# A change to a kernel

A Trainium2 kernel in raw Bass. Each change is traced through the code before it is run; then its result is given, and at the end why.

## The inputs

From the reference program:

~~~python
D_MODEL = 2048
BATCH = 1
SEQ = 256
DEPTH = 1
GRID_W = 64
WIN_H = 8
WIN_W = 16
Q_BLOCK = 128
HEAD_DIM = 128
NA_WIDTH = D_MODEL // 2
NA_HEADS = NA_WIDTH // HEAD_DIM
SSM_WIDTH = D_MODEL // 4
SSM_CH = 16
SSM_GROUPS = SSM_WIDTH // SSM_CH
SSM_STATE = 64
MEM_WIDTH = D_MODEL // 4
MEM_HEADS = 4
MEM_HEAD_DIM = MEM_WIDTH // MEM_HEADS
N_MEM = 256
MIX_WIDTH = NA_WIDTH + SSM_WIDTH + MEM_WIDTH
IN_WIDTH = 3 * NA_WIDTH + SSM_WIDTH + MEM_WIDTH
D_FF = 4 * D_MODEL
EPS = 1e-6
DT_MIN = 1e-3
DT_MAX = 1e-1
LAM_RE_MAX = -1e-4
_first_inputs = first_inputs
_narrow_inputs = first_inputs
HEAD_DIM_2 = 64
GROUP_HEADS = 8
GROUP_WIDTH = GROUP_HEADS * HEAD_DIM_2
N_GROUPS = 4
MIX_WIDTH_2 = N_GROUPS * GROUP_WIDTH
D_FF_2 = 4 * D_MODEL
NEG_INF = -1e30
BIG = 1e9
MLA_Q_RANK = 384
MLA_KV_RANK = 128
MLA_NOPE = 64
MLA_ROPE = 32
MLA_V = HEAD_DIM_2
ROPE_THETA = 10000.0
NSA_KV_HEADS = 2
NSA_KV_WIDTH = NSA_KV_HEADS * HEAD_DIM_2
NSA_CMP_LEN = 32
NSA_CMP_STRIDE = 16
NSA_TOP_N = 8
def setup_inputs(seed=0):
    out = dict(first_inputs(seed))
    for name, value in second_inputs(seed + 1).items():
        if name != "x":
            out[name + "_2"] = value
    return out
def setup_inputs(seed=0):
    import zlib
    import numpy as np
    out = dict(_drawn_inputs(seed))
    spreads = {}
    factors = {'ssm_lam_re': 64.0,
     'b_glu': 3.181,
     'mla_q_norm_2': 8.0,
     'mla_kv_norm_2': 3.906,
     'fox_b_f_2': 23.344,
     'nsa_cmp_pos_2': 3.379,
     'swa_sinks_2': 8.0,
     'ssm_b_re': 3.49,
     'ssm_b_im': 3.377,
     'ssm_c_re': 3.415,
     'ssm_c_im': 3.537}
    for name, (base, spread) in spreads.items():
        noise = np.random.default_rng([zlib.crc32(name.encode()), seed]).standard_normal(out[name].shape)
        drawn = base * np.exp(spread * noise) if base else spread * noise
        out[name] = __import__('jax').numpy.asarray(drawn.astype(out[name].dtype))
    for name, factor in factors.items():
        out[name] = (out[name] * factor).astype(out[name].dtype)
    return out
~~~

## The kernel

This version passes the check below. Parts that the changes do not touch are left out, as marked.

~~~python
import concourse.bass as bass
from concourse import mybir
from contextlib import ExitStack
import numpy as np
S = 256
P = 128
TT = S // P
D = 2048
KT = D // P
DFF = 4 * D
FT = DFF // P
EPS = 1e-6
# ... lines 13 to 31 left out
SPLIT = 2
SLOT = 2048
HALF = SLOT // 2
# ... lines 35 to 39 left out
for _n, _w in GAINS:
    GCOL[_n] = sum(w for n, w in GAINS if n in GCOL)
NG = sum(w for _, w in GAINS)
STREAM = [("memk", 4, True, 1), ("memv", 4, True, 1), ("u", 4, False, 1)]
STREAM += [(g, 4, False, 1) for g in ("q0", "k0", "qm")]
STREAM += [("q1", 4, True, 1), ("k1", 4, True, 1), ("glu", 1, False, 1), ("v0", 4, True, 1), ("v1", 4, True, 1), ("wout1", 16, True, 0), ("ff1_1", 64, True, 16), ("ff2_1", 64, True, 0)]
STREAM += [("mla_c", 4, True, 0), ("small", 2, True, 0), ("nk", 4, True, 0), ("uqa", 1, False, 0), ("uqb", 1, False, 0),
           ("nv", 4, True, 0), ("ukv", 1, False, 0), ("cmpk", 1, False, 0), ("cmpv", 1, False, 0), ("nq", 4, True, 0),
           ("sq", 4, True, 0), ("fq", 4, True, 0), ("fk", 4, True, 0), ("fva", 2, True, 0), ("fvb", 2, True, 0),
           ("wout2", 16, True, 0), ("ff1_2", 64, True, 16), ("ff2_2", 64, True, 0)]
SLOT0 = {n: sum(x[1] for x in STREAM[:i]) for i, (n, *_) in enumerate(STREAM)}
SPLIT0 = {n: sum(x[1] for x in STREAM[:i] if x[2]) for i, (n, *_) in enumerate(STREAM)}
ACC0 = {n: sum(x[3] for x in STREAM[:i]) for i, (n, *_) in enumerate(STREAM)}
SPLIT_OF = {}
for _n, _k, _s, _ in STREAM:
    for _j in range(_k if _s else 0):
        SPLIT_OF[SLOT0[_n] + _j] = SPLIT0[_n] + _j
# ... lines 57 to 95 left out
class Marks:
    def __init__(self, eng, sem, book):
        self.eng, self.sem, self.book, self.n = eng, sem, book, 0
    def did(self, ins, *name):
        ins.then_inc(self.sem, 1)
# ... lines 101 to 103 left out
    def own(self):
        self.eng.wait_ge(self.sem, self.n)
def program(nc, A, out, seen, book):
# ... lines 107 to 111 left out
    with ctx:
        def sem(name):
            return ctx.enter_context(nc.semaphore(name))
        def place(name, a, cols, dt=f32):
            return nc.alloc_sbuf_tensor_at(name, [P, cols], dt, offset=16512 + 4 * a)[:, :]
        def over(name, a, cols):
            return place(name, a, cols, mybir.dt.float32r)
# ... lines 119 to 124 stand in the diff
        mixh_t = over("mem_high", 28672, KT * S)
        region = place("region", 32768, 18784)
        ident, ones, gains = place("ident", 51552, P), place("ones", 51680, S), place("gains", 51936, NG)
        rinv, st = place("rinv", 52120, 4 * S), place("small_stats", 53144, 40)
# ... lines 129 to 148 left out
        bbarE, cdE = tiles(place("x_behind", 22528, 2048), 0, 16, P), R(16640, 64, 32)
# ... lines 150 to 153 left out
        angle = [tuple(tiles(scratch, 6144 + 1024 * b + 512 * i, 4, HT) for i in range(2)) for b in range(2)]
        same_step = mix_t[:, 2048 - 256:2048].rearrange("p (i c) -> p i c", c=32)
        rotated = [tuple(R(4096 + 512 * i, 4, HT) for i in range(4)),
# ... lines 157 to 164 left out
        pair_x = [tuple(xs_t[:, 1024 * b + 512 * i:1024 * b + 512 * i + 512] for i in range(2)) for b in range(2)]
# ... lines 166 to 168 left out
        sums_w = {n: (t[:, 1792:3328], t13_low, t[:, 3328:3840]) for n, t in (("ff2_1", mixh_t), ("ff2_2", xres_over))}
        sums_x = {n: (t[:, 0:896], t[:, 896:1792]) for n, t in (("ff2_1", mixh_t), ("ff2_2", xres_over))}
        sums_at = [(rinv, place("sums", 22528, 1024)), (region[:, 16384:17408], region[:, 17408:18432])]
# ... lines 172 to 213 left out
        pe_done, act_done, dve_done, pool_done = sem("pe_done"), sem("act_done"), sem("dve_done"), sem("pool_done")
        slot_loaded = [sem(f"slot{i}_loaded") for i in range(RING)]
        rounded = sem("rounded")
        split_ready = sem("split_ready")
        split_used = sem("split_used")
        acc_freed = sem("acc_freed")
        half_done = sem("half_done")
        hidden_low, hidden_ready = sem("hidden_low"), sem("hidden_ready")
        half0_loaded, quarter_loaded = sem("half0_loaded"), sem("quarter_loaded")
        quarter_rounded, quarter_ready = sem("quarter_rounded"), sem("quarter_ready")
        mem_first = sem("mem_first_tiles_loaded")
        gains_loaded, ident_loaded = sem("gains_loaded"), sem("ident_loaded")
        mem_loaded, x_loaded = [sem(f"mem{c}_loaded") for c in range(4)], sem("x_loaded")
        ssm_loaded, na_loaded = sem("ssm_loaded"), sem("na_loaded")
        blk2_loaded, t5_in, t5_out, t5_loaded = sem("blk2_loaded"), sem("t5_in"), sem("t5_out"), sem("t5_loaded")
        out_written = sem("out_written")
# ... lines 230 to 248 left out
        def wait_piece(eng, product, t, c):
# ... lines 250 to 253 left out
            else:
                eng.wait_ge(split_used, SPLIT0[product] + SLOTS[product])
# ... lines 256 to 263 left out
        def unit(qs, ks, bias, scale, v, mix_tile, base, hd, probs, probTs, nkeys=S, sink=None, gate=None,
                 extra=None, first=True, last=True):
# ... lines 266 to 280 left out
        def duo(heads, q, k, scale, v, outs, biases=None, sink=False, gate=None, extra=False, nkeys=S):
            return dict(heads=heads, q=[q(h) for h in heads], k=[k(h) for h in heads], scale=scale, v=v, outs=outs,
# ... lines 283 to 350 left out
        for g, j in WOVEN_SLOTS:
            TICKS[g, j] = list(range(TAIL0, TAIL0 + WOVEN[g][j]))
            TAIL0 += WOVEN[g][j]
        DONE_BY = {"fq": "sq", "fk": "fq", "fva": "fk", "fvb": "fva"}
        BODY = 8
# ... lines 356 to 362 stand in the diff
        HIDDEN_OF = {"ff2_1": 0, "ff2_2": FT // 4}
        def plain_count(h, r):
# ... lines 365 to 370 stand in the diff
            return hid_f[:, 512 * r + a:512 * r + a + width]
        def scratch_of(h, r):
            return sums_at[1 if (h, r) == (0, SUMMED[0]) else 0]
        def ring_slot(n):
            return ring[:, (n % RING) * SLOT:(n % RING + 1) * SLOT]
        def split_slot(t, k):
            return t[:, (k % SPLIT) * SLOT:(k % SPLIT + 1) * SLOT]
# ... lines 378 to 382 left out
        def _(sp):
            state = {"n": 0}
            def load(src, cols=SLOT):
                n = state["n"]
                if n >= RING:
                    if n - RING in SPLIT_OF:
                        sp.wait_ge(split_ready, 2 * (SPLIT_OF[n - RING] + 1))
                    else:
                        sp.wait_ge(pe_done, at("slot", n - RING))
                dst = ring_slot(n)[:, 0:cols]
# ... lines 393 to 401 left out
            def up(name, w):
                for j in range(BODY):
                    load(rows(w, 512 * (j // 4), 512, SK * (j % 4)))
                n0, k0 = SLOT0[name], SPLIT0[name]
                with sp.Fori(1, FF1_ITERS) as i:
                    for j in range(BODY):
                        sp.wait_ge(split_ready, i * (2 * BODY) + 2 * (k0 + j - RING + 1))
                        kt0 = SK * (j % 4)
                        src = w[kt0 * P:(kt0 + SK) * P, bass.ds(i * 1024 + 512 * (j // 4), 512)]
                        sp.dma_start(ring_slot(n0 + j).rearrange("p (k c) -> p k c", k=SK),
                                     src.rearrange("(k p) c -> p k c", p=P)).then_inc(slot_loaded[(n0 + j) % RING], 16)
                state["n"] = n0 + BODY * FF1_ITERS
            def down(name, w):
                for j in range(BODY):
                    load(rows(w, 0, 1024, 2 * j, 2))
                n0, k0 = SLOT0[name], SPLIT0[name]
                for lo, hi, back, c0 in ((1, FF2_ITERS // 2, 0, 0), (FF2_ITERS // 2, FF2_ITERS, DFF, 1024)):
                    with sp.Fori(lo, hi) as i:
                        for j in range(BODY):
                            sp.wait_ge(split_ready, i * (2 * BODY) + 2 * (k0 + j - RING + 1))
                            src = w[bass.ds(i * (2 * BODY * P) + (2 * P * j - back), 2 * P), c0:c0 + 1024]
                            sp.dma_start(ring_slot(n0 + j).rearrange("p (k c) -> p k c", k=2),
                                         src.rearrange("(k p) c -> p k c", p=P)).then_inc(slot_loaded[(n0 + j) % RING], 16)
                state["n"] = n0 + BODY * FF2_ITERS
            w = A["w_mem_kv"]
            sp.dma_start(ring_slot(0)[:, 0:512], w[0:P, 0:512]).then_inc(quarter_loaded, 16)
            sp.dma_start(mem_f[:, 0:2], A["memT"][:, 0:2]).then_inc(mem_first, 16)
            sp.dma_start(ring_slot(0)[:, 512:1024], w[P:2 * P, 0:512]).then_inc(half0_loaded, 16)
            sp.dma_start(mem_f[:, 2:4], A["memT"][:, 2:4]).then_inc(mem_loaded[0], 16)
            sp.dma_start(ring_slot(0)[:, SLOT // 2:SLOT].rearrange("p (k c) -> p k c", k=2), rows(w, 0, 512, 2, 2)).then_inc(slot_loaded[0], 16)
            state["n"] += 1
            for c in range(1, 4):
                sp.dma_start(mem_f[:, 4 * c:4 * c + 4], A["memT"][:, 4 * c:4 * c + 4]).then_inc(mem_loaded[c], 16)
                load(rows(w, 0, 512, SK * c))
            sp.dma_start(xres[:, :, :], A["xT"]).then_inc(x_loaded, 16)
            load(rows(w, 512, 512, 0))
            sp.dma_start(rinv[:, S:S + 96], A["ssm_p"]).then_inc(ssm_loaded, 16)
            sp.dma_start(bd, A["ssm_b"]).then_inc(ssm_loaded, 16)
            load(rows(w, 512, 512, SK))
            sp.dma_start(cd, A["ssm_c"]).then_inc(ssm_loaded, 16)
            sp.dma_start(iota, A["iota"]).then_inc(ssm_loaded, 16)
            for c in range(2, 4):
                load(rows(w, 512, 512, SK * c))
            w = A["w_in"]
            for c0 in (3072, 0, 1024, 3584, 512, 1536):
                group(w, c0)
            load(rows(A["w_glu"], 0, 512, 0))
            for c0 in (2048, 2560):
                group(w, c0)
            for c0 in (0, D // 2):
                for a in (8, 10):
                    load(rows(A["w_out"], c0, D // 2, a, 2))
            for kt in (*range(12, 16), *range(0, 4)):
                load(A["w_out"][P * kt:P * kt + P, :])
            sp.wait_ge(dve_done, at("scaled", U1 - 1))
            sp.dma_start(xres[:, :, :], A["xT"]).then_inc(x_loaded, 16)
            for kt in range(4, 8):
                load(A["w_out"][P * kt:P * kt + P, :])
            up("ff1_1", A["w_ff1"])
            down("ff2_1", A["w_ff2"])
            w = A["w_in_2"]
# ... lines 463 to 466 left out
            sp.dma_start(region[:, 10240:10784], A["block2"][:, 0:544]).then_inc(blk2_loaded, 16)
            sp.dma_start(region[:, 10784:10880], A["block2"][:, 1056:1152]).then_inc(blk2_loaded, 16)
            sp.dma_start(mix_t[:, 1024:1536], A["block2"][:, 544:1056]).then_inc(blk2_loaded, 16)
            sp.dma_start(mix_t[:, 3328:3584], A["cmp_w2"]).then_inc(blk2_loaded, 16)
            sp.dma_start(mix_t[:, 3584:3648], A["cmp_pos"]).then_inc(blk2_loaded, 16)
            group(w, 2560)
            for j in range(2):
                load(rows(A["w_uq"], 384 * j, 384, 0, 3), 3 * 384)
            group(w, 3072, 384)
            load(A["w_ukv"], 1024)
            for j in range(2):
                load(A["cmp_w1"][j])
# ... lines 479 to 483 left out
            for c0 in (0, D // 2):
                for a in (0, 2):
                    load(rows(A["w_out_2"], c0, D // 2, a, 2))
            for kt in (*range(8, 16), *range(4, 8)):
                load(A["w_out_2"][P * kt:P * kt + P, :])
            up("ff1_2", A["w_up_2"])
            down("ff2_2", A["w_down_2"])
# ... lines 491 to 493 left out
                else:
                    sp.wait_ge(dve_done, at("final", "out", t, c))
                r = slice(P * t, P * t + P)
                sp.dma_start(out[:, 4 * c:4 * c + 4, r], xn[:, 4 * c:4 * c + 4, r]).then_inc(out_written, 16)
            sp.wait_ge(out_written, len(OUT_ORDER) * 16)
# ... lines 499 to 504 stand in the diff
        TURN_AFTER = 0
        BU_AFTER = {2 + PERIOD * i: i for i in range(CHUNKS)}
        Y_AFTER = {**{11 + PERIOD * i: i for i in range(CHUNKS - 2)}, 49: CHUNKS - 2, 58: CHUNKS - 1}
        UNITS_AFTER = {70 + 4 * i: i for i in range(11)}
        GLU_AFTER, SSM_SUM_AFTER, MEM_SUM_AFTER = 79, 98, 103
        @block.tensor
        def _(pe):
            m = Marks(pe, pe_done, book)
            state = {"n": 0}
            def take():
# ... lines 515 to 517 left out
                return n, ring_slot(n)
# ... lines 519 to 562 left out
            def group3(name, norm_name, h, l, form="wide", width=512, sk=SK, after=None):
                acc_free(name)
                cols = width // P
                for j in range(KT // sk):
                    k = SPLIT_OF[SLOT0[name] + j]
                    wh, wl = (split_slot(t, k)[:, 0:sk * width].rearrange("p (k c) -> p k c", k=sk) for t in (wh_t, wl_t))
                    for q in range(sk):
# ... lines 570 to 574 left out
                        elif name == "memk" and kt == 1:
                            pe.wait_ge(split_ready, 1)
                        elif q % (sk // 2) == 0:
                            pe.wait_ge(split_ready, 2 * k + 1 + q // (sk // 2))
# ... lines 579 to 584 left out
            def split_group(name, form="wide", between=None):
                acc_free(name)
                for j in range(KT // SK):
                    k = SPLIT_OF[SLOT0[name] + j]
                    state["n"] += 1
                    if name == "q1":
                        pe.wait_ge(dve_done, at("x", "low", j))
                    wh, wl = (split_slot(t, k).rearrange("p (k c) -> p k c", k=SK) for t in (wh_t, wl_t))
                    for q in range(SK):
                        kt = SK * j + q
                        if q % (SK // 2) == 0:
                            pe.wait_ge(split_ready, 2 * k + 1 + q // (SK // 2))
# ... lines 597 to 613 left out
            def up(name, norm_name, product, scaled_by=None, between=None):
                k0, a0 = SPLIT0[name], ACC0[name]
# ... lines 616 to 619 left out
                def low(g, w, kt):
# ... lines 621 to 624 left out
                def body(i, first=False):
                    if first:
                        first_columns(product, scaled_by)
                    for j in range(BODY):
# ... lines 629 to 631 left out
                        pe.wait_ge(split_ready, i * (2 * BODY) + 2 * k + (1 if first and j < 4 else 2))
                        wh, wl = (split_slot(t, k).rearrange("p (k c) -> p k c", k=SK) for t in (wh_t, wl_t))
                        for q in range(SK):
                            kt = SK * (j % 4) + q
                            if first and j < 4 and q == SK // 2:
                                pe.wait_ge(split_ready, 2 * k + 2)
# ... lines 638 to 651 left out
                            if first and j < 4:
                                last = low(g, wl[:, q], kt)
                        if not (first and j < 4):
                            for q in range(SK):
                                last = low(g, wl[:, q], SK * (j % 4) + q)
# ... lines 657 to 664 left out
            def down(name):
                k0, a0 = SPLIT0[name], ACC0[name]
                th, t13_low, t2_low = sums_w[name]
                sh, sl = sums_x[name]
                def plain(h, r, banks=(0, 1, 2, 3)):
                    n, k = plain_count(h, r), k0 + PAIRS * h + r
                    x_high, x_low = pair_x[n % 2]
                    wh, wl = split_slot(wh_t, k0 + n), split_slot(wl_t, k0 + n)
# ... lines 673 to 678 stand in the diff
                        t, o = b // 2, ps[:, 4 + b, :]
                        if (h, r) == (1, 0):
                            pe.wait_ge(dve_done, at(name, "kept", b))
                        for q in range(2):
                            x, c = slice(256 * q + P * t, 256 * q + P * t + P), slice(1024 * q + 512 * (b % 2), 1024 * q + 512 * (b % 2) + 512)
# ... lines 684 to 686 left out
                        if r == PAIRS - 1 and b < 3:
# ... lines 688 to 690 left out
                def summed(h, r):
                    k, s = k0 + PAIRS * h + r, SUMMED0[name] + summed_count(h, r)
                    def product(bank, x, wh, wl, c, d=None):
                        x, o, d = slice(P * x, P * x + P), ps[:, bank, :], c if d is None else d
                        c, d = slice(512 * c, 512 * c + 512), slice(512 * d, 512 * d + 512)
                        begin = r == SUMMED[0] and bank < 4
# ... lines 697 to 699 left out
                    if (h, r) == (0, SUMMED[0]):
                        pe.wait_ge(acc_freed, a0)
                    elif r == SUMMED[0]:
                        pe.wait_ge(dve_done, at(name, "combined", 1))
                    pe.wait_ge(sums_ready, 3 * s + 2)
                    pe.wait_ge(split_ready, 2 * k + 1)
# ... lines 706 to 710 left out
                    pe.wait_ge(split_ready, 2 * k + 2)
# ... lines 712 to 714 left out
                for h in range(2):
                    crossed = PAIRS - 2 if (name, h) == ("ff2_2", 1) else PAIRS
                    for r in range(crossed):
                        if r in SUMMED:
# ... lines 719 to 721 left out
                    for banks in ((0, 1, 2), (3,)):
                        for r in range(crossed, PAIRS):
                            plain(h, r, banks)
                state["n"] += 2 * PAIRS
            def token_sum(name, sq):
# ... lines 727 to 729 left out
                m.did(last, name, "sum")
# ... lines 731 to 881 left out
            def left_half(k, n, pos, first):
                pe.wait_ge(split_ready, 2 * k + n + 1)
# ... lines 884 to 888 left out
            def first_rows(k, order, free, between):
                for i, t in enumerate(order):
                    pe.wait_ge(*free[t])
                    for n in range(2):
                        if i == 0:
                            pe.wait_ge(split_ready, 2 * k + n + 1)
# ... lines 895 to 901 left out
            def right_halves(k, pos, first, before=()):
                pe.wait_ge(split_ready, 2 * k + 2)
# ... lines 904 to 913 left out
            def full_rows(name, norm_name):
                for j in range(4, 2 * BODY):
                    k = SPLIT0[name] + j
                    pe.wait_ge(dve_done, at(norm_name, "out", j // 4))
                    pe.wait_ge(split_ready, 2 * k + 2)
# ... lines 919 to 1057 left out
            def dense(name, form="wide", width=512, sk=SK, after=None):
# ... lines 1059 to 1063 left out
                for j in range(KT // sk):
                    k = SPLIT_OF[SLOT0[name] + j]
                    wh, wl = (split_slot(t, k)[:, 0:sk * width].rearrange("p (k c) -> p k c", k=sk) for t in (wh_t, wl_t))
                    for q in range(sk):
                        kt = sk * j + q
                        if q % (sk // 2) == 0:
                            pe.wait_ge(split_ready, 2 * k + 1 + q // (sk // 2))
# ... lines 1071 to 1221 left out
        def _(act):
# ... lines 1223 to 1275 left out
            def half_rows(name, product, scale=None):
# ... lines 1277 to 1279 left out
                act.wait_ge(split_used, SPLIT0[product] + SLOTS[product])
                m.did(nc.scalar.activation(ytok[:, 1, RIGHT], half_rows_ps(product, 1, True), ACT.Copy,
                                           scale=1.0 if scale is None else scale[:, 1:2]), name, "rows_a")
            def round_slot(name, j, i=0, cols=SLOT):
                n, k = SLOT0[name] + j, SPLIT0[name] + j
                act.wait_ge(slot_loaded[n % RING], i * (16 * BODY // RING) + 16 * (n // RING + 1))
                if k >= SPLIT:
                    act.wait_ge(split_used, i * BODY + (k - SPLIT + 1))
                for h in range(2):
                    r = slice(cols // 2 * h, cols // 2 * (h + 1))
                    nc.scalar.activation(split_slot(wh_t, k)[:, r], ring_slot(n)[:, r], ACT.Copy).then_inc(rounded, 1)
            def round_part(name, j, h):
                n, k = SLOT0[name] + j, SPLIT0[name] + j
                act.wait_ge(slot_loaded[n % RING], 16 * (n // RING + 1))
                if k >= SPLIT:
                    act.wait_ge(split_used, k - SPLIT + 1)
                r = slice(SLOT // 2 * h, SLOT // 2 * (h + 1))
                nc.scalar.activation(split_slot(wh_t, k)[:, r], ring_slot(n)[:, r], ACT.Copy).then_inc(rounded, 1)
# ... lines 1298 to 1314 left out
            def evac_hidden(name, g, i=0):
                act.wait_ge(split_used, i * BODY + (SPLIT0[name] + 4 * (g + 1)))
# ... lines 1317 to 1332 left out
            def final_left(t):
                act.wait_ge(chunk_ready, PLAIN0["ff2_2"] + plain_count(1, 29))
# ... lines 1335 to 1340 left out
            def final_root(t):
                v = var[:, t:t + 1]
                act.wait_ge(dve_done, at("final", "rec", t))
                m.did(nc.scalar.activation(v, v, ACT.Sqrt, scale=float(D)), "final", "root", t)
                m.own()
                for c in (1, 3):
                    y = ytok[:, t, 512 * c:512 * c + 512]
                    m.did(nc.scalar.activation(y, y, ACT.Copy, scale=v), "final", "row", t, c)
            def final_out(t, c):
                act.wait_ge(pe_done, at("final", "turned", t, c))
                for k in range(4):
                    m.did(nc.scalar.activation(xn[:, 4 * c + k, P * t:P * t + P], turned_bank(t, c)[:, k], ACT.Copy,
                                               scale=gain("final", 4 * c + k)), "final", "out", t, c)
# ... lines 1354 to 1368 left out
            def plain(name, h, r):
                n, k, c = SLOT0[name] + PAIRS * h + r, SPLIT0[name] + plain_count(h, r), plain_count(h, r)
                if h == 0:
                    act.wait_ge(hidden_ready, HIDDEN_OF[name] + r // 2 + 1)
                act.wait_ge(split_used, SPLIT0[name] + (slot_before(c - 2, PLAIN) + 1 if c >= 2 else c - 1))
                act.wait_ge(gains_loaded, 16)
                nc.scalar.activation(pair_x[c % 2][0], pair_of(r), ACT.Copy).then_inc(chunk_rounded, 1)
                act.wait_ge(slot_loaded[n % RING], 16 * (n // RING + 1))
# ... lines 1377 to 1382 stand in the diff
                sums_a, sums_b = scratch_of(h, r)
                th, sh = sums_w[name][0], sums_x[name][0]
                if h == 0:
                    act.wait_ge(hidden_ready, HIDDEN_OF[name] + r // 2 + 1)
                if c:
                    act.wait_ge(quad_used, s)
                else:
                    act.wait_ge(split_used, SPLIT0[name])
# ... lines 1391 to 1394 left out
                for half_ in range(2):
                    a = slice(SLOT // 2 * half_, SLOT // 2 * (half_ + 1))
                    nc.scalar.activation(quad_high[:, a], w[:, a], ACT.Copy).then_inc(rounded, 1)
                if c:
                    act.wait_ge(split_used, SPLIT0[name] + slot_before(c - 1, SUMMED) + 1)
# ... lines 1400 to 1402 left out
            def first_product(name, passes):
                act.wait_ge(split_used, SPLIT0[name] + PAIRS * (passes - 1) + SUMMED[-1] + 1)
                act.wait_ge(t5_out, 16)
                if (name, passes) == ("ff2_2", 2):
# ... lines 1407 to 1409 left out
            def down(name, pending, between=None, home_done=None):
                for h in range(2):
                    for r in range(PAIRS):
                        if r in SUMMED:
# ... lines 1414 to 1418 left out
                        if (h, r) == (1, PAIRS // 2) and between is not None:
                            between()
                        if (h, r) in ((1, PAIRS - 4), (1, PAIRS - 3)) and home_done is not None:
                            home_done(r - (PAIRS - 4))
                        if r == PAIRS - 3:
                            first_product(name, h + 1)
            def home_row(name, t):
                act.wait_ge(dve_done, at("ff2_1", "kept", 3))
                act.wait_ge(chunk_ready, PLAIN0["ff2_1"] + plain_count(1, 25))
# ... lines 1428 to 1457 left out
            def round_half(name, j, h):
                n, k = SLOT0[name] + j, SPLIT0[name] + j
                if h == 0:
                    act.wait_ge(slot_loaded[n % RING], 16 * (n // RING + 1))
                    act.wait_ge(split_used, k - SPLIT + 1)
                r = slice(HALF * h, HALF * (h + 1))
                nc.scalar.activation(split_slot(wh_t, k)[:, r], ring_slot(n)[:, r], ACT.Copy).then_inc(rounded, 1)
# ... lines 1465 to 1500 left out
            act.dma_start(gains[:, :], A["gains"]).then_inc(gains_loaded, 16)
            act.dma_start(ident[:, :], A["ident"]).then_inc(ident_loaded, 16)
# ... lines 1503 to 1509 left out
            for c in range(4):
                for half in range(2):
                    if (c, half) == (0, 0):
                        act.wait_ge(quarter_loaded, 16)
                        nc.scalar.activation(wh_t[:, 0:512], ring[:, 0:512], ACT.Copy).then_inc(quarter_rounded, 1)
                        mem_high(c, half)
                        act.wait_ge(half0_loaded, 16)
                        nc.scalar.activation(wh_t[:, 512:1024], ring[:, 512:1024], ACT.Copy).then_inc(rounded, 1)
# ... lines 1518 to 1575 left out
            def na_loads():
                act.wait_ge(dve_done, at("x", "out"))
                act.wait_ge(dve_done, at("cd_stepped"))
                act.dma_start(na_mask, A["na_mask"]).then_inc(na_loaded, 16)
# ... lines 1580 to 1671 left out
            act.wait_ge(split_used, SPLIT0["v1"] + 2)
# ... lines 1673 to 1695 left out
            act.dma_start(hot, A["t5"][:, 0:512]).then_inc(t5_in, 16)
            act.dma_start(rel[0:BUCKETS], A["rel"]).then_inc(t5_in, 16)
            act.dma_start(t5mask, A["t5"][:, 512:1024]).then_inc(t5_in, 16)
# ... lines 1699 to 1788 left out
            for (g, j), (nxt, q) in zip(WOVEN_SLOTS, AHEAD):
                ticks = TICKS[g, j]
                for c, p in enumerate(ticks):
# ... lines 1792 to 1810 left out
                    if p == FOX0 + 2:
                        m.own()
                        m.did(nc.scalar.activation(xo[:, 8:12], mix[:, 12:16], ACT.Square), "window", "sq", 1)
                        act.wait_ge(split_used, SPLIT0["fvb"] + 1)
# ... lines 1815 to 1837 left out
            down("ff2_2", lambda: evac_hidden("ff1_2", 1, FF1_ITERS - 1))
# ... lines 1839 to 1849 left out
        def _(pool):
# ... lines 1851 to 1855 left out
            for i in range(CHUNKS):
# ... lines 1857 to 1859 left out
                m.did(nc.gpsimd.tensor_scalar(whole, whole, MAGIC, MAGIC, ALU.add, ALU.subtract))
# ... lines 1861 to 1864 left out
                m.did(nc.gpsimd.tensor_tensor(turns, turns, whole, ALU.subtract))
# ... lines 1866 to 1869 left out
            pool.wait_ge(na_loaded, 16 * 17)
            for h in range(NA_HEADS):
                m.did(nc.gpsimd.tensor_tensor(na_bias[:, h], na_bias[:, h], na_mask, ALU.add), "na_masked")
            def gather(name, c, sq, a):
                pool.wait_ge(act_done, at(name, "sq", c))
# ... lines 1875 to 1883 stand in the diff
            m.did(nc.gpsimd.tensor_tensor(mla_sq[:, 0], mla_sq[:, 0], mla_sq[:, 2], ALU.add), "mlan", "gathered", 0)
# ... lines 1885 to 1890 stand in the diff
            V = nc.vector
            def tt(o, a, b, op, *name):
                m.did(V.tensor_tensor(o, a, b, op), *name)
            def fold(name, sq, cs=(1, 2, 3)):
                for c in cs:
# ... lines 1896 to 1904 left out
            def token_factor(name):
                dve.wait_ge(pe_done, at(name, "sum"))
# ... lines 1907 to 1941 left out
            def rows(name, product, scale=None):
                if scale is None:
# ... lines 1944 to 1946 left out
                dve.wait_ge(split_used, SPLIT0[product] + SLOTS[product])
                if scale is None:
                    ins = V.tensor_copy(ytok[:, 1, LEFT], half_rows_ps(product, 1, False))
                else:
                    ins = V.tensor_scalar(ytok[:, 1, LEFT], rows_ps(1)[:, LEFT], scale[:, 1:2], None, ALU.mult)
                m.did(ins, name, "rows")
            def wait_bank(name, passes, b):
                if b < 3:
                    dve.wait_ge(bank_done, BANK0[name] + 3 * (passes - 1) + b + 1)
                else:
                    dve.wait_ge(split_used, SPLIT0[name] + PAIRS * passes)
            def combine(name, passes):
# ... lines 1959 to 1964 left out
                tt(h22, ps[:, 1, :], h21, ALU.subtract)
                tt(h12, ps[:, 1, :], h12, ALU.subtract, name, "combined", passes)
# ... lines 1967 to 1971 left out
            def whole(name, t, c):
                b = 2 * t + c - 2
                wait_bank("ff2_1", 2, b)
# ... lines 1975 to 1987 left out
            def final_left(t):
                dve.wait_ge(chunk_rounded, PLAIN0["ff2_2"] + plain_count(1, 29))
                dve.wait_ge(chunk_ready, PLAIN0["ff2_2"] + plain_count(1, 29))
# ... lines 1991 to 1999 left out
            def final_whole(t, c):
                b = 2 * t + c - 2
                wait_bank("ff2_2", 2, b)
# ... lines 2003 to 2035 left out
            def moments(name, dims, bank=4):
                dve.wait_ge(pe_done, at(name, "sum"))
# ... lines 2038 to 2045 left out
            def moment(name, row, d, got):
                dve.wait_ge(pe_done, at(name, "sum"))
# ... lines 2048 to 2059 left out
            def part_low(name, product, c):
# ... lines 2061 to 2063 left out
                tt(xl[:, r], mix[:, a:a + 4], xh[:, r].bitcast(f32), ALU.subtract, name, "out", c)
            def low_gained(name, t, after):
                dve.wait_ge(act_done, at(name, "high", t))
                m.did(V.scalar_tensor_tensor(xl[:, t], xres[:, t], gain(name, t), xh[:, t].bitcast(f32),
                                             ALU.mult, ALU.subtract), name, "out", t)
# ... lines 2069 to 2072 left out
            def slot_half(name, j, h, i=0, cols=SLOT):
                n, k = SLOT0[name] + j, SPLIT0[name] + j
                dve.wait_ge(rounded, i * (2 * BODY) + (2 * k + h + 1))
                r = slice(cols // 2 * h, cols // 2 * (h + 1))
                V.tensor_tensor(split_slot(wl_t, k)[:, r], ring_slot(n)[:, r], split_slot(wh_t, k)[:, r].bitcast(f32),
                                ALU.subtract).then_inc(split_ready, 1)
            def low(name, j, i=0, cols=SLOT):
                for h in range(2):
                    slot_half(name, j, h, i, cols)
            def norm_split(name, src, full, h, l, groups, col=None):
                dve.wait_ge(act_done, at(name, "rinv"))
                m.own()
                def lows(c):
                    dve.wait_ge(act_done, at(name, "high", c))
                    r = slice(4 * c, 4 * c + 4)
                    tt(l[:, r], full[:, r], h[:, r].bitcast(f32), ALU.subtract, name, "out", c)
# ... lines 2089 to 2100 left out
            def up(name, norm_name, between=None):
# ... lines 2102 to 2111 left out
                def body(i, first=False):
                    for j in range(4 if first else 0, BODY):
                        low(name, j, i)
# ... lines 2115 to 2133 left out
            def down(name, up_ends, home_done=None, ahead=None):
                sh, sl = sums_x[name]
                th, t13_low, t2_low = sums_w[name]
                def plain(h, r):
                    n, k, c = SLOT0[name] + PAIRS * h + r, SPLIT0[name] + plain_count(h, r), plain_count(h, r)
# ... lines 2139 to 2149 stand in the diff
                    t1, t2, t13 = sums_a[:, 0:512], sums_b[:, 0:512], sums_a.rearrange("p (b c) -> p b c", c=512)
                    s1, s2, s4 = sums_b[:, 512:640], sums_b[:, 768:896], sums_b[:, 896:1024]
                    s13 = sums_b[:, 512:768].rearrange("p (b c) -> p b c", c=P)
                    x = pair_of(r).rearrange("p (b c) -> p b c", c=P)
                    if h == 0:
                        dve.wait_ge(hidden_ready, HIDDEN_OF[name] + r // 2 + 1)
                    if (h, r) == (0, SUMMED[0]):
                        dve.wait_ge(t5_out, 16)
                    elif (h, r) == (0, SUMMED[1]):
                        dve.wait_ge(split_used, SPLIT0[name])
                    c = summed_count(h, r)
                    if c:
                        dve.wait_ge(split_ready, 2 * (SPLIT0[name] + slot_before(c - 1, SUMMED) + 1))
                    V.tensor_tensor(s13, x[:, 0:2], x[:, 2::-2], ALU.subtract).then_inc(sums_made, 1)
# ... lines 2164 to 2166 left out
                    V.tensor_tensor(s2, s1, x[:, 1], ALU.subtract).then_inc(sums_made, 1)
# ... lines 2168 to 2173 left out
                def summed(h, r):
                    n, k, s = SLOT0[name] + PAIRS * h + r, SPLIT0[name] + PAIRS * h + r, SUMMED0[name] + summed_count(h, r)
                    sums_a, sums_b = scratch_of(h, r)
                    dve.wait_ge(sums_rounded, 4 * s + 1)
                    V.tensor_tensor(sl[:, 0:384], pair_of(r, P, 384), sh[:, 0:384].bitcast(f32), ALU.subtract).then_inc(sums_ready, 1)
                    dve.wait_ge(rounded, 2 * k + 2)
                    V.tensor_tensor(quad_low, ring_slot(n), quad_high.bitcast(f32), ALU.subtract).then_inc(split_ready, 1)
                    dve.wait_ge(sums_rounded, 4 * s + 2)
                    V.tensor_tensor(sl[:, 384:896], sums_b[:, 512:1024], sh[:, 384:896].bitcast(f32), ALU.subtract).then_inc(sums_ready, 1)
                    dve.wait_ge(sums_rounded, 4 * s + 3)
                    V.tensor_tensor(t13_low, sums_a, th[:, 0:1024].bitcast(f32), ALU.subtract).then_inc(sums_ready, 1)
                    dve.wait_ge(sums_rounded, 4 * s + 4)
                    V.tensor_tensor(t2_low, sums_b[:, 0:512], th[:, 1024:1536].bitcast(f32), ALU.subtract).then_inc(split_ready, 1)
                last_summed, last_squared = up_ends
                for h in range(2):
                    for r in range(PAIRS):
                        if (h, r) in ((1, PAIRS - 3), (1, PAIRS - 2)) and home_done is not None:
                            home_done(r - (PAIRS - 3))
                        if r == PAIRS - 2:
                            combine(name, h + 1)
                        if (h, r) == (1, PAIRS - 1) and ahead is not None:
                            for t in range(TT):
                                ahead(t)
                        if r == 0:
                            sums(h, SUMMED[0])
                            if h:
                                keep(name, 0)
                        elif r + 1 in SUMMED[1:]:
                            sums(h, r + 1)
                        if r in SUMMED:
# ... lines 2204 to 2234 left out
                    ins = V.tensor_scalar(e, scores_ps(i, S), x["scale"], None, ALU.mult)
                else:
                    ins = V.scalar_tensor_tensor(e, scores_ps(i, S), x["scale"], x["bias"], ALU.mult, ALU.add)
# ... lines 2238 to 2254 left out
            def low_half(name, j, h):
                n, k = SLOT0[name] + j, SPLIT0[name] + j
                dve.wait_ge(rounded, 2 * k + h + 1)
                r = slice(HALF * h, HALF * (h + 1))
                V.tensor_tensor(split_slot(wl_t, k)[:, r], ring_slot(n)[:, r], split_slot(wh_t, k)[:, r].bitcast(f32),
                                ALU.subtract).then_inc(split_ready, 1)
# ... lines 2261 to 2274 left out
                        ins = V.scalar_tensor_tensor(by_t(prob2[:, r, a, 0:TT * n]), by_t(ps[:, 4 + a, 0:TT * n]), x["scale"],
                                                     near(h, slice(CMP_LEN - 1, S, CMP_STRIDE)), ALU.mult, ALU.add)
# ... lines 2277 to 2336 left out
            for c in range(4):
                for half in range(2):
                    if (c, half) == (0, 0):
                        dve.wait_ge(quarter_rounded, 1)
                        V.tensor_tensor(wl_t[:, 0:512], ring[:, 0:512], wh_t[:, 0:512].bitcast(f32), ALU.subtract).then_inc(quarter_ready, 1)
                        mem_low(c, half)
                        dve.wait_ge(rounded, 1)
                        V.tensor_tensor(wl_t[:, 512:1024], ring[:, 512:1024], wh_t[:, 512:1024].bitcast(f32), ALU.subtract).then_inc(split_ready, 1)
# ... lines 2345 to 2352 left out
            dve.wait_ge(pe_done, at("mem", "sum"))
# ... lines 2354 to 2362 left out
            dve.wait_ge(split_used, SPLIT0["memk"] + 4)
# ... lines 2364 to 2443 left out
            dve.wait_ge(split_used, SPLIT0["memv"] + 4)
# ... lines 2445 to 2592 left out
            dve.wait_ge(pe_done, at("attn2", "sum"))
# ... lines 2594 to 2681 left out
            for (g, j), (nxt, q) in zip(WOVEN_SLOTS, AHEAD):
                ticks = TICKS[g, j]
                for c, p in enumerate(ticks):
# ... lines 2685 to 2689 left out
                    if (g, j) == ("fk", 3):
                        dve.wait_ge(split_used, SPLIT0["fk"] + 4)
# ... lines 2692 to 2784 left out
def kernel(**inputs):
    import concourse.bacc as bacc
    from concourse.bass_utils import run_bass_kernel_spmd
    data = pack(inputs)
    def build(seen, book):
        nc = bacc.Bacc("TRN2", target_bir_lowering=False, num_devices=1)
        A = {k: nc.dram_tensor(f"in_{k}", v.shape, mybir.dt.from_np(v.dtype), kind="ExternalInput").ap() for k, v in data.items()}
# ... lines 2792 to 2800 left out
~~~

## The check

Each version is built for the chip and then run in the instruction-level simulator with its race detector on. The run must end, and the outputs must be finite and agree with the reference within bounds. A version can fail by a data race, a semaphore race, a deadlock, NaN or inf, wrong values, a read of memory that it has not written, or a refusal by the build. The simulator fills memory that was never written with NaN and refuses most reads of bytes that still belong to an earlier tile.

## Change 1, to the kernel above

~~~diff
--- before.py
+++ after.py
@@ -119,6 +119,7 @@
         ring = place("raw_weights", 0, RING * SLOT)
         wh_t, wl_t = over("w_high", 8192, SPLIT * SLOT), over("w_low", 12288, SPLIT * SLOT)
         scratch = place("scratch", 8192, 2 * SPLIT * SLOT)
+        wl_f = place("w_low_sums", 12288, SPLIT * SLOT)
         xs_t, meml_t = over("x_split", 16384, 2 * KT * S), over("mem_low", 20480, KT * S)
         xn_t, xl_f = place("x_over_high", 16384, KT * S), place("x_over_low", 20480, KT * S)
         xres_t, mix_t = place("residual", 24576, KT * S), place("mixed", 28672, KT * S)
@@ -356,7 +357,8 @@
         FF1_ITERS = DFF // 1024
         WOUT_ITERS, FF2_ITERS = KT // BODY, FT // BODY
         PAIRS = FT // 2
-        SUMMED = (2, 5, 7, 10, 12, 15, 17, 20, 22, 25, 27)
+        SUMMED = tuple(range(2, 28, 2))
+        ADDED = tuple(range(3, 28, 2))
         PLAIN = tuple(r for r in range(PAIRS) if r not in SUMMED)
         SUMMED0, PLAIN0 = {"ff2_1": 0, "ff2_2": 2 * len(SUMMED)}, {"ff2_1": 0, "ff2_2": 2 * len(PLAIN)}
         BANK0 = {"ff2_1": 0, "ff2_2": 6}
@@ -365,6 +367,8 @@
             return len(PLAIN) * h + sum(q < r for q in PLAIN)
         def summed_count(h, r):
             return len(SUMMED) * h + sum(q < r for q in SUMMED)
+        def added_count(name, h, r):
+            return len(ADDED) * (2 * (name == "ff2_2") + h) + sum(q < r for q in ADDED)
         def slot_before(count, slots):
             return PAIRS * (count // len(slots)) + slots[count % len(slots)]
         def pair_of(r, a=0, width=512):
@@ -499,6 +503,7 @@
         chunk_rounded, chunk_ready = sem("chunk_rounded"), sem("chunk_ready")
         sums_made, sums_rounded, sums_ready = sem("sums_made"), sem("sums_rounded"), sem("sums_ready")
         bank_done, quad_used = sem("bank_done"), sem("quad_used")
+        negated, low_added = sem("negated"), [sem(f"low{i}_added") for i in range(2)]
         HIDDEN0 = {"ff1_1": 0, "ff1_2": FT // 4}
         GAINS_OF = {"mlp": "mlp_pre"}
         PERIOD = 6
@@ -673,6 +678,9 @@
                     if banks[0] == 0:
                         pe.wait_ge(chunk_ready, PLAIN0[name] + n + 1)
                         pe.wait_ge(split_ready, 2 * (k + 1))
+                        if r in ADDED:
+                            a = added_count(name, h, r)
+                            pe.wait_ge(low_added[a % 2], 16 * (a // 2 + 1))
                     if (h, r) == (0, 0):
                         pe.wait_ge(acc_freed, a0 - 1)
                     for b in banks:
@@ -1377,6 +1385,9 @@
                 for half_ in range(2):
                     w = slice(SLOT // 2 * half_, SLOT // 2 * (half_ + 1))
                     nc.scalar.activation(split_slot(wh_t, k)[:, w], ring_slot(n)[:, w], ACT.Copy).then_inc(rounded, 1)
+                    if half_ == 0 and r in ADDED:
+                        act.wait_ge(rounded, 2 * (SPLIT0[name] + PAIRS * h + r) + 1)
+                        nc.scalar.activation(split_slot(wl_f, k)[:, w], split_slot(wh_t, k)[:, w].bitcast(f32), ACT.Copy, scale=-1.0).then_inc(negated, 1)
             def summed(name, h, r):
                 n, c = SLOT0[name] + PAIRS * h + r, summed_count(h, r)
                 s, w = SUMMED0[name] + c, ring_slot(n)
@@ -1875,9 +1886,17 @@
                 m.did(nc.gpsimd.tensor_tensor(sq[:, a:a + 2], sq[:, a:a + 2], sq[:, a + 2:a + 4], ALU.add))
                 m.own()
                 m.did(nc.gpsimd.tensor_tensor(sq[:, a], sq[:, a], sq[:, a + 1], ALU.add), name, "gathered", c)
+            def lows_added(name, w):
+                for h in range(2):
+                    for r in ADDED:
+                        k, a = SPLIT0[name] + plain_count(h, r), added_count(name, h, r)
+                        pool.wait_ge(negated, a + 1)
+                        pool.dma_start(split_slot(wl_f, k)[:, 0:HALF], w[2 * P * r:2 * P * r + P, 1024 * h:1024 * h + 1024],
+                                       accum_op=ALU.add).then_inc(low_added[a % 2], 16)
             gather("ssmn", 0, early_sq, 0)
             gather("memn", 0, early_sq, 4)
             gather("outn", 0, near_sq, 0)
+            lows_added("ff2_1", A["w_ff2"])
             pool.wait_ge(act_done, at("mlan", "sq", 0))
             m.did(nc.gpsimd.tensor_tensor(mla_sq[:, 0], mla_sq[:, 0], mla_sq[:, 1], ALU.add))
             m.own()
@@ -1885,6 +1904,7 @@
             gather("latent", 0, xo, 0)
             gather("window", 0, xo, 4)
             gather("window", 1, xo, 8)
+            lows_added("ff2_2", A["w_down_2"])
         @block.vector
         def _(dve):
             m = Marks(dve, dve_done, book)
@@ -2139,11 +2159,11 @@
                     x_high, x_low = pair_x[c % 2]
                     dve.wait_ge(chunk_rounded, PLAIN0[name] + c + 1)
                     V.tensor_tensor(x_low, pair_of(r), x_high.bitcast(f32), ALU.subtract).then_inc(chunk_ready, 1)
-                    for half_ in range(2):
+                    for half_ in range(1 if r in ADDED else 0, 2):
                         w = slice(SLOT // 2 * half_, SLOT // 2 * (half_ + 1))
                         dve.wait_ge(rounded, 2 * (SPLIT0[name] + PAIRS * h + r) + half_ + 1)
                         V.tensor_tensor(split_slot(wl_t, k)[:, w], ring_slot(n)[:, w], split_slot(wh_t, k)[:, w].bitcast(f32),
-                                        ALU.subtract).then_inc(split_ready, 1)
+                                        ALU.subtract).then_inc(split_ready, 2 if r in ADDED else 1)
                 def sums(h, r):
                     n, s = SLOT0[name] + PAIRS * h + r, SUMMED0[name] + summed_count(h, r)
                     (sums_a, sums_b), w = scratch_of(h, r), ring_slot(n).rearrange("p (b c) -> p b c", c=512)
~~~

### Trace

1. The hunks, in order.
- `wl_f`: a plain fp32 name at offset 12288, 4096 columns, over the bytes of `wl_t` (float32r) and the upper half of `scratch`.
- `SUMMED` becomes 2, 4, ..., 26 (13 entries, was 11); `ADDED` is 3, 5, ..., 27 (13 entries); `PLAIN` shrinks from 21 to 19.
- `added_count` numbers the added pairs across both products.
- Three new semaphores: `negated`, `low_added[0]`, `low_added[1]`.
- TensorE `plain` waits on `low_added[a % 2]`.
- ScalarE `plain` writes minus the high half into `wl_f`, columns 0:1024 of a split slot.
- GpSimd `lows_added`: an accumulating DMA from DRAM into the same columns, called twice.
- VectorE `plain` drops half 0 for added pairs and increments `split_ready` by 2.

2. Counts. FT = 64, PAIRS = 32. PLAIN = 0, 1, 3, 5, ..., 27, 28, 29, 30, 31. SUMMED0 = 0, 26 and PLAIN0 = 0, 38 follow from the lengths. `added_count` runs 0..12, 13..25 (ff2_1), 26..38, 39..51 (ff2_2). The ring is placed at 0 and `wh_t` at 8192, which leaves four slots. `r == PAIRS - 3` (29) and `PAIRS - 2` (30) still come after SUMMED[-1] = 26.

3. Does the DMA fetch the rows that the ring slot holds? The sync queue loads slot j from `rows(w, 0, 1024, 2 * j, 2)`, and in the loop from row `i * (2 * BODY * P) + (2 * P * j - back)`, which is 256·r, columns `c0:c0 + 1024`, laid out with k=2. Half 0 is rows 256r..256r+127. The new source `w[2 * P * r:2 * P * r + P, 1024 * h:1024 * h + 1024]` is that block, shape [128, 1024]. For r = 27 the rows end at 7040, inside 8192. So minus high plus raw equals VectorE's former raw minus high.

4. Legality. The Trainium skill, "DMA: Bandwidth & Descriptors", ties accumulation during DMA to the GpSimd queue, and `pool.dma_start` issues it there. Source and destination are both fp32, so no cast joins it. The page warns that an accumulating DMA loses other writes to the same bytes. VectorE writes only columns 1024:2048 of that slot for added pairs, so the bytes are disjoint. The ScalarE Copy has fp32 input, fp32 output and an immediate scale. TensorE then reads these bytes as float32r under `wl_t`, written under the fp32 name `wl_f`. Whether the build objects to that, the Trainium skill does not say; it stays an open risk.

5. Ordering of the new write chain. All SPLIT0 offsets are taken relative to k0. Negate reads `wh_t` half 0 after `act.wait_ge(rounded, 2 * (SPLIT0[name] + PAIRS * h + r) + 1)`, the count its own preceding activation produces: two increments per pair, 7 at r = 3. May negate overwrite `wl_f` while TensorE still reads that slot? The wait is `split_used >= slot_before(c - 2, PLAIN) + 1`. For r = 3, c = 2: PLAIN[0] + 1 = 1, pair 0, same slot parity. For r = 27, c = 14: PLAIN[12] = 23, value 24. For h = 1, r = 3, c = 21: `slot_before(19)` = 32, value 33, pair (1, 0) with c = 19. Each closes. The DMA follows `pool.wait_ge(negated, a + 1)`, and TensorE waits for the full 16.

6. Can two DMAs in flight share one `low_added` semaphore? DMA a+2 needs negate a+2. For a = 0: negate at r = 7 (c = 4) waits for `split_used` 4, which is TensorE finishing r = 3, after its wait on `low_added[0] >= 16`. Across h: a = 12 (r = 27) and a = 14 (h = 1, r = 5, c = 22, wait 34) are ordered the same way. The targets `16 * (a // 2 + 1)` give 16, 16, 32, ..., 416 at a = 51, matching GpSimd's alternation.

7. GpSimd queue position. `lows_added("ff2_1")` stands before the "mlan" wait and `lows_added("ff2_2")` stands last; both follow program order of the products. `negated` depends on ScalarE, which depends on `split_used` from earlier pairs only. No cycle appears.

8. The `split_ready` count in VectorE order. Plain pair: +1, +1. Summed pair: +1 after `quad_low`, +1 after `t2_low`. Added pair: one instruction, +2. Running values relative to 2·k0: r = 0 gives 1, 2; r = 1 gives 3, 4; r = 2 gives 5, 6; r = 3 jumps 6 to 8; r = 4 gives 9, 10; r = 5 jumps to 12. Totals per pair stay 2. Does any wait name a skipped value (7, 11, ...)? TensorE plain waits `2 * (k + 1)`, which is 8 at r = 3. TensorE summed waits `2 * k + 1` and `2 * k + 2`, 9 and 10 at r = 4. The sync queue waits even values, and `sums` waits `2 * (slot_before(c - 1, SUMMED) + 1)`, 6 for `sums(0, 4)`. Every waited value is reached exactly, all increments from one engine. Semaphore rule: compute semaphores increment by 1 according to the Trainium skill, "Trainium Kernel Development and Optimization", among its key constraints; an increment of 2 departs from that wording and is a second risk of refusal that the printed lines cannot settle.

9. The removed wait. For added pairs VectorE no longer waits on `rounded` half 0, only on `2 * k + 2`, which ScalarE's strict FIFO places after half 0. Ring reuse: the sync queue overwrites slot n after `split_ready` for pair n − 4 reaches its even value. VectorE's half-1 instruction waited for `rounded` 2k+2, which covers both ScalarE reads of the ring; negate reads `wh_t`, not the ring. VectorE's write of `wl_t` half 1 follows the same wait, behind ScalarE's `split_used` wait.

10. The next write to `wh_t` in the same slot must follow negate's read. It is ScalarE plain c+2, behind `split_used` of pair c, whose matmuls waited on `low_added`, hence on `negated`. The chain holds. After r = 27 (c = 14), r = 29 (c = 16) rewrites half 0 by VectorE behind the same chain, so the DMA write is finished.

11. The new spacing of SUMMED. In the old tuple 5, 7 were already two apart; new are 2, 4 at the start. `sums(h, 2)` is issued at r = 0 and `sums(h, 4)` at r = 3. At (0, 4) VectorE waits `split_used >= SPLIT0[name]`, and `hidden_ready` r // 2 + 1 = 3. `scratch_of` switches to `sums_at[0]` there. Where `up_ends` steps (`last_summed`, `last_squared`) are placed lies in lines 2204 onward, left out. In h = 1, `sums(1, 2)` (c = 13) waits for 2·27 = 54, long reached. `final_left` and `home_row` use `plain_count(1, 29)` = 35 and `plain_count(1, 25)` = 32, computed from the new PLAIN. With `crossed` = 30, added pairs all run with the full bank set. Two more summed pairs per half alter rounding slightly, with split operands.

12. Weighing. No printed line shows a certain fault. The riskiest new access is the accumulating DMA into `wl_f`, closed before by `pool.wait_ge(negated, a + 1)` and after by `pe.wait_ge(low_added[a % 2], 16 * (a // 2 + 1))`. Remaining possibilities, in the order met: a refusal over fp32-written bytes read as float32r or over the increment of 2, then a race on `sums_at[0]` in hidden lines now reached at r = 3. None is shown by the code, so the version is expected to pass.

Verdict before the run: it passes the check (chance of passing: 57 in 100).

### Result

The version read memory that it had not written, or went out of bounds.

~~~text
RuntimeError: Attempt to read data for sbuf tensor w_low_51 (id: 8) accessed memory that's potentially conflicting with
  - w_low_sums_53 (line 116, 
~~~

## Trying a fix

The message, cut after "(line 116, ", concerns a read of `w_low_51` (id 8) whose bytes conflict with `w_low_sums_53`; 116 is the allocation line inside `place`. Both names start at 12288 and have 4096 columns. For r = 3 ScalarE writes minus the high half through `wl_f`, the Pool DMA adds into that name, and TensorE reads the low weights through `wl_t`. Step 4 saw this pair of names but feared a refusal by the build over dtype; the order of events was sound. The added `wl_f` line, with its two uses, set the fault off. Writer and reader need one allocation. Changing the two writers suffices: ScalarE writes `wl_t` directly, and the DMA sees that tensor bitcast to fp32, so it makes no cast. No other printed line names `wl_f`.

~~~diff
--- before.py
+++ after.py
@@ -120,5 +120,4 @@
         wh_t, wl_t = over("w_high", 8192, SPLIT * SLOT), over("w_low", 12288, SPLIT * SLOT)
         scratch = place("scratch", 8192, 2 * SPLIT * SLOT)
-        wl_f = place("w_low_sums", 12288, SPLIT * SLOT)
         xs_t, meml_t = over("x_split", 16384, 2 * KT * S), over("mem_low", 20480, KT * S)
         xn_t, xl_f = place("x_over_high", 16384, KT * S), place("x_over_low", 20480, KT * S)
@@ -1388,5 +1387,5 @@
                     if half_ == 0 and r in ADDED:
                         act.wait_ge(rounded, 2 * (SPLIT0[name] + PAIRS * h + r) + 1)
-                        nc.scalar.activation(split_slot(wl_f, k)[:, w], split_slot(wh_t, k)[:, w].bitcast(f32), ACT.Copy, scale=-1.0).then_inc(negated, 1)
+                        nc.scalar.activation(split_slot(wl_t, k)[:, w], split_slot(wh_t, k)[:, w].bitcast(f32), ACT.Copy, scale=-1.0).then_inc(negated, 1)
             def summed(name, h, r):
                 n, c = SLOT0[name] + PAIRS * h + r, summed_count(h, r)
@@ -1892,5 +1891,5 @@
                         k, a = SPLIT0[name] + plain_count(h, r), added_count(name, h, r)
                         pool.wait_ge(negated, a + 1)
-                        pool.dma_start(split_slot(wl_f, k)[:, 0:HALF], w[2 * P * r:2 * P * r + P, 1024 * h:1024 * h + 1024],
+                        pool.dma_start(split_slot(wl_t, k)[:, 0:HALF].bitcast(f32), w[2 * P * r:2 * P * r + P, 1024 * h:1024 * h + 1024],
                                        accum_op=ALU.add).then_inc(low_added[a % 2], 16)
             gather("ssmn", 0, early_sq, 0)
~~~

All writes and reads of the low weights now carry the allocation `w_low`, so the named conflict cannot recur. Addresses, counts and semaphore targets are unchanged, and negating an already rounded high half should stay exact. The DMA stores an unrounded fp32 difference that TensorE reads as float32r; this may be refused, or change values slightly. A race in the new chain could also have been hidden. The waits recounted in steps 5, 6 and 10 favour a pass. Chance of passing: 72 in 100.

The patched version was refused by the build.

~~~text
DOES NOT COMPILE: [INTERNAL_ERROR] [NCC_INLA001] Unhandled exception with message: === BIR verification failed ===
Reason: Instruction output is consumed by FP32r matmult I-940 but is not rounded to FP32r
Instruction: I-13676
Opcode: DMACopy
Instruction Source: (DMACopy: I-13676)Source Kernel "build:"File "kernel.py",line 1893
Output index: 0
Argument AP:
Access Pattern: [[4096,128],[1,1024]]
Offset: 0
Memory Location: {w_low_51}@SB<0,65664>(128x16384)#Internal DebugInfo: <w_low_51||[128, 4096]>
[cut]
~~~

### A second try, on top of the first

The first cause is not contradicted, but its patch fell short: the build now stops before any simulation, so the read conflict was not reached. The message, cut at its end, names DMACopy I-13676 at line 1893, the `pool.dma_start` in `lows_added`. Its output is `w_low_51`, [[4096,128],[1,1024]] at offset 0, and FP32r matmult I-940 consumes that memory though the output is not rounded to FP32r. The `.bitcast(f32)` added by the first try presents the destination as plain fp32; under the separate name `wl_f` the same unrounded write had not been linked to the matmul. The DMA writes the tensor that the FP32r matmult consumes, so it must have a float32r output. The Trainium skill's DMA page treats a float32r destination as a cast, permitted on the GpSimd queue, as accumulation is. ScalarE already writes float32r.

~~~diff
--- before.py
+++ after.py
@@ -1891,5 +1891,5 @@
                         k, a = SPLIT0[name] + plain_count(h, r), added_count(name, h, r)
                         pool.wait_ge(negated, a + 1)
-                        pool.dma_start(split_slot(wl_t, k)[:, 0:HALF].bitcast(f32), w[2 * P * r:2 * P * r + P, 1024 * h:1024 * h + 1024],
+                        pool.dma_start(split_slot(wl_t, k)[:, 0:HALF], w[2 * P * r:2 * P * r + P, 1024 * h:1024 * h + 1024],
                                        accum_op=ALU.add).then_inc(low_added[a % 2], 16)
             gather("ssmn", 0, early_sq, 0)
~~~

The output now has dtype float32r, which should answer the rounding check, and one allocation still serves ScalarE, the DMA and TensorE. Addresses and counts stay as they were. The new risk is the combination of cast and accumulation: it may be refused, and if the source is rounded before the addition the low part nearly cancels and values lose accuracy. A race in the chain has also not yet been tested, so the odds are moderate. Chance of passing: 56 in 100.

The patched version passed the check.

The run bears out both steps: one allocation for writers and reader, and a float32r output on the accumulating DMA, though it was not run on a chip. It does not show whether the cast rounds before or after the addition. The shared allocation leaves every address and wait as it was, so by itself it answers only the simulator's ownership check; the float32r destination is what has the DMA's result rounded for the matmul. Together they cure the fault and give up only the plain fp32 sum, and pairs in `ADDED` still skip VectorE's half 0. No second printed place needs mending.

## Why change 1 failed

Two rules decide the case. The check refuses most reads of bytes that still belong to another tile, this matmul's among them, and no wait changes their owner. `scratch` overlays the same bytes in the passing kernel, but there VectorE rewrote both halves as `wl_t` before TensorE read them. For `r in ADDED`, `range(1 if r in ADDED else 0, 2)` removes that rewrite for columns 0:1024, and at q = 0 TensorE's slice `1024 * q + 512 * (b % 2)` lies in those columns.

The build's rule came to light second: in this kernel, an output written under the name that an FP32r matmult reads must be rounded to FP32r. VectorE's write under `wl_t` had met it before the change, since `over` gives float32r. The DMA meets it only when its destination keeps that dtype.

`negated` and `low_added` order the accesses, so no stale bytes would be read on a chip. What plain fp32 bytes read as float32r would do there was not run.

The trace in hindsight. Step 4 reached the pair: "TensorE then reads these bytes as float32r under `wl_t`, written under the fp32 name `wl_f`." It treated this only as a type question for the build and did not apply the check's ownership rule. The type question was sound as well, but it showed only once the write carried the name that TensorE reads. Step 9 followed the wait that VectorE lost, not the write. Step 12's "No printed line shows a certain fault" is therefore false: the read is refused on every schedule.

The counts in steps 2, 5, 6, 8 and 11 recount correctly. The increment of 2 feared in step 8 and the spacing of step 11 remain in the patched version, so neither caused this. The increment still departs from the constraint quoted in step 8; it was not run on a chip.

To carry over. When a change places a second name over an SBUF buffer and moves a write to it, check for each reader that the last write of those bytes uses the reader's own name, and, for an FP32r matmul, that each activation, `tensor_tensor` or kernel-input DMA output it consumes is rounded to FP32r. A correct semaphore chain satisfies neither the simulator's ownership check nor the build's rounding check.
